# A change to a kernel

A Trainium2 kernel in Tile. Each change is traced through the code before it is run; then its result is given, and at the end why.

## The inputs

From the reference program:

~~~python
D_MODEL = 1024
BATCH = 1
SEQ = 256
DEPTH = 2
HEAD_DIM = 64
Q_BLOCK = 128
MIX_W = 256
N_BRANCH = 4
SB_HEADS = 4
NSA_HEADS = 4
NSA_GATES = 3
CMP_LEN = 32
CMP_STRIDE = 16
SEL_LEN = 64
SEL_TOPK = 16
WINDOW = 512
RET_HEADS = 4
RET_CHUNK = 128
GLA_HEADS = 4
GLA_DK = 32
GLA_DV = 64
GLA_LOWRANK = 16
GLA_TAU = 16.0
GLA_CHUNK = 64
PEER_HEADS = 8
N_KEYS = 128
N_EXPERTS = N_KEYS * N_KEYS
PEER_TOPK = 16
PEER_QDIM = 256
PEER_BLOCK = 128
DN_ALPHA = (2 * DEPTH) ** 0.25
DN_BETA = (8 * DEPTH) ** -0.25
LN_EPS = 1e-5
NEG = -1e30
IN_WIDTHS = (
    MIX_W, MIX_W, MIX_W,
    NSA_HEADS * HEAD_DIM,
    HEAD_DIM, HEAD_DIM, HEAD_DIM, HEAD_DIM, HEAD_DIM, HEAD_DIM,
    NSA_HEADS * NSA_GATES,
    MIX_W, MIX_W, MIX_W, MIX_W,
    GLA_HEADS * GLA_DK, GLA_HEADS * GLA_DK,
    GLA_HEADS * GLA_DV, GLA_HEADS * GLA_DV,
    GLA_LOWRANK,
    N_BRANCH * D_MODEL,
)
IN_TOTAL = sum(IN_WIDTHS)
kernel_name = 'hybrid_sb_nsa_ret_gla_peer_deepnorm'
def setup_inputs(seed: int = 0) -> dict:
    key = jax.random.key(seed)
    ks = jax.random.split(key, 24)
    f32 = jnp.float32
    L = DEPTH
    def nrm(k, shape, scale):
        return jax.random.normal(k, shape, f32) * scale
    return {
        'x': nrm(ks[0], (BATCH, SEQ, D_MODEL), 1.0),
        'ln_in_g': 1.0 + nrm(ks[1], (D_MODEL,), 0.02),
        'ln_in_b': nrm(ks[2], (D_MODEL,), 0.02),
        'w_in': nrm(ks[3], (L, D_MODEL, IN_TOTAL), D_MODEL ** -0.5),
        'nsa_cmp_pos': nrm(ks[4], (L, CMP_LEN, HEAD_DIM), 0.1),
        'nsa_cmp_wk': nrm(ks[5], (L, CMP_LEN * HEAD_DIM, HEAD_DIM), (CMP_LEN * HEAD_DIM) ** -0.5),
        'nsa_cmp_wv': nrm(ks[6], (L, CMP_LEN * HEAD_DIM, HEAD_DIM), (CMP_LEN * HEAD_DIM) ** -0.5),
        'ret_gn_g': 1.0 + nrm(ks[7], (L, MIX_W), 0.02),
        'ret_gn_b': nrm(ks[8], (L, MIX_W), 0.02),
        'gla_w_alpha': nrm(ks[9], (L, GLA_LOWRANK, GLA_HEADS * GLA_DK), GLA_LOWRANK ** -0.5),
        'gla_b_alpha': nrm(ks[10], (L, GLA_HEADS * GLA_DK), 0.1),
        'gla_norm_g': 1.0 + nrm(ks[11], (L, GLA_HEADS * GLA_DV), 0.02),
        'w_branch': nrm(ks[12], (L, N_BRANCH, MIX_W, D_MODEL), DN_BETA * MIX_W ** -0.5),
        'w_out': nrm(ks[13], (L, D_MODEL, D_MODEL), DN_BETA * D_MODEL ** -0.5),
        'ln1_g': 1.0 + nrm(ks[14], (L, D_MODEL), 0.02),
        'ln1_b': nrm(ks[15], (L, D_MODEL), 0.02),
        'peer_wq': nrm(ks[16], (L, D_MODEL, PEER_HEADS * PEER_QDIM), D_MODEL ** -0.5),
        'peer_keys': nrm(ks[17], (L, PEER_HEADS, 2, N_KEYS, PEER_QDIM // 2), (PEER_QDIM // 2) ** -0.5),
        'peer_u': nrm(ks[18], (L, N_EXPERTS, D_MODEL), D_MODEL ** -0.5),
        'peer_v': nrm(ks[19], (L, N_EXPERTS, D_MODEL), DN_BETA * PEER_HEADS ** -0.5),
        'ln2_g': 1.0 + nrm(ks[20], (L, D_MODEL), 0.02),
        'ln2_b': nrm(ks[21], (L, D_MODEL), 0.02),
    }
def setup_inputs(seed=0):
    import zlib
    import numpy as np
    out = dict(_drawn_inputs(seed))
    spreads = {}
    factors = {'nsa_cmp_pos': 5.289,
     'ret_gn_g': 25.381,
     'ret_gn_b': 25.373,
     'gla_w_alpha': 4.853,
     'gla_b_alpha': 8.0,
     'gla_norm_g': 24.595,
     'nsa_cmp_wk': 3.246}
    for name, (base, spread) in spreads.items():
        noise = np.random.default_rng([zlib.crc32(name.encode()), seed]).standard_normal(out[name].shape)
        drawn = base * np.exp(spread * noise) if base else spread * noise
        out[name] = jnp.asarray(drawn.astype(out[name].dtype))
    for name, factor in factors.items():
        out[name] = (out[name] * factor).astype(out[name].dtype)
    return out
~~~

## The kernel

This version passes the check below. Parts that the changes do not touch are left out, as marked.

~~~python
import math
from contextlib import ExitStack, nullcontext
import numpy as np
import concourse.bass as bass
import concourse.tile as tile
from concourse import mybir
from concourse._compat import with_exitstack
F32 = mybir.dt.float32
F32R = mybir.dt.float32r
F16 = mybir.dt.float16
I32 = mybir.dt.int32
U32 = mybir.dt.uint32
# ... lines 13 to 15 left out
PSUM = bass.MemoryType.PSUM
P = 128
S = 256
D = 1024
ND = D // P
# ... lines 21 to 24 left out
NB = 128
RUNS = [16, 8, 5, 4, 3, 2, 2, 2] + [1] * 8
NCAND = sum(RUNS)
# ... lines 28 to 43 left out
def make_consts():
# ... lines 45 to 49 left out
    s_, t_ = i[:, None], i[None, :]
# ... lines 51 to 72 left out
    for h in range(4):
        sl = 2.0 ** (-8.0 * (h + 1) / 4)
        for tb in range(2):
# ... lines 76 to 95 left out
def lay_out(x, ln_in_g, ln_in_b, w_in, nsa_cmp_pos, nsa_cmp_wk, nsa_cmp_wv, ret_gn_g, ret_gn_b,
            gla_w_alpha, gla_b_alpha, gla_norm_g, w_branch, w_out, ln1_g, ln1_b,
            peer_wq, peer_keys, peer_u, peer_v, ln2_g, ln2_b):
    A = lambda v: np.ascontiguousarray(np.asarray(v))
    w_in = A(w_in)
    L = w_in.shape[0]
# ... lines 102 to 109 left out
    wt = w_in[:, :, cols].reshape(L, ND, P, N_T + 32, P).transpose(0, 3, 2, 1, 4)
    c1 = r(512, 256) + r(1932, 256)
    c2 = r(2700, 256) + r(1216, 64) + r(1344, 64) + r(1408, 12) + r(3212, 16)
    wn1 = w_in[:, :, c1].reshape(L, 4, 2, P, 512).transpose(0, 1, 3, 2, 4)
    wn2 = w_in[:, :, c2].reshape(L, 4, 2, P, 412).transpose(0, 1, 3, 2, 4)
    pos = A(nsa_cmp_pos).reshape(L, 16, 2, 64).transpose(0, 2, 3, 1).reshape(L, P, 16)
    wk = A(nsa_cmp_wk).reshape(L, 16, P, 64).transpose(0, 2, 1, 3)
# ... lines 117 to 123 stand in the diff
    consts, masks, small = make_consts()
    d = dict(
# ... lines 126 to 132 stand in the diff
@with_exitstack
def trunk(ctx: ExitStack, tc: tile.TileContext, a: dict, out: bass.AP):
    nc = tc.nc
    L = a["wt"].shape[0]
    mm = nc.tensor.matmul
    act = nc.scalar.activation
    tt = nc.vector.tensor_tensor
    ts = nc.vector.tensor_scalar
    stt = nc.vector.scalar_tensor_tensor
    root = ctx.enter_context(tc.tile_pool(name="root", bufs=1))
    stream = ctx.enter_context(tc.tile_pool(name="stream", bufs=3))
# ... lines 144 to 149 stand in the diff
    identr = small[:, 0:128]
    iota = small[:, 128:256]
    onec = root.tile([P, 1], F32, name="onec")
    nc.vector.memset(onec, 1.0)
# ... lines 154 to 156 left out
    xh = root.tile([P, ND, S], F32R, name="xh")
    xl = root.tile([P, ND, S], F32R, name="xl")
    def bank(name):
        return psr.tile([P, 512], F32, tag="rot", name=name)
    def abank(name):
        return psa.tile([P, 512], F32, tag="att", name=name)
    def two(name):
        return psb[0].tile([P, 2, 512], F32, tag="two", name=name)
    def split(raw, hi, lo, pool=False):
        act(hi, raw, AF.Copy)
        if pool:
            nc.gpsimd.tensor_tensor(lo, raw, hi.bitcast(F32), op=ALU.subtract)
        else:
            last_lo[0] = tt(lo, raw, hi.bitcast(F32), op=ALU.subtract)
    last_lo, last_mm, ln_end = [None], [None], [None]
    def unit(src, shape=(P, D), pool=False, where=None):
        raw = stream.tile(list(shape), F32, tag="raw", name="raw")
        nc.sync.dma_start(raw, src)
        hi = (where or stream).tile(list(shape), F32R, tag="hi", name="hi")
# ... lines 176 to 181 stand in the diff
        return mm(o, al, bh, start=False, stop=stop)
    def tblock(src, o, pool=False, fresh=False):
        hi, lo = unit(src, (P, ND, P), pool)
        if fresh:
            for n, (w, x_) in enumerate(((hi, xh), (lo, xh), (hi, xl))):
                for k in range(ND):
                    last_mm[0] = mm(o, w[:, k, :], x_[:, k, :], start=n == 0 and k == 0, stop=n == 2 and k == ND - 1)
            return
        for k in range(ND):
            last_mm[0] = three(o, hi[:, k, :], lo[:, k, :], xh[:, k, :], xl[:, k, :], k == 0, k == ND - 1)
# ... lines 192 to 196 left out
    def layer_norm(get, g_src, b_src, pool, last=None):
        g = pool.tile([P, D], F32, tag="lng", name="lng", bufs=1)
        b = pool.tile([P, D], F32, tag="lnb", name="lnb", bufs=1)
        for t_, s_ in ((g, g_src), (b, b_src)):
            nc.sync.dma_start(t_, bass.AP(tensor=s_.tensor, offset=s_.offset, ap=[[0, P], [1, D]]))
        def block(tb):
            st = tiny.tile([P, 2, 6], F32, tag="lnst", name="lnst")
# ... lines 204 to 210 left out
            for k in range(2):
# ... lines 212 to 218 left out
                pt = abank("pt")
# ... lines 220 to 233 left out
    def natural(y, parts, first, last, tbs=(0, 1)):
        for tb, half in ((0, None), (1, 0), (1, 1)):
            if tb not in tbs:
                continue
            sl = slice(tb * P, (tb + 1) * P)
            for n, (ah, al, hi, lo) in enumerate(parts):
                for h in ((0, 1) if half is None else (half,)):
                    hs = slice(h * 512, h * 512 + 512)
                    o = y[tb][h]
                    mm(o, ah[:, sl], hi[:, hs], start=first and n == 0, stop=False)
                    mm(o, ah[:, sl], lo[:, hs], start=False, stop=False)
                    mm(o, al[:, sl], hi[:, hs], start=False, stop=last and n == len(parts) - 1)
# ... lines 246 to 255 stand in the diff
            tmp = eb.enter_context(tc.tile_pool(name=f"tmp{l}", bufs=1, reuse_waits="tile"))
            last_exp = [None]
            tc.keep_in_program_order(nc.scalar.preload_act_table_set("natural_log_exp_and_others"))
            def proj_pair(b0, n, dst, scale=1.0, func=AF.Copy):
                o = bank("o_t")
                for j in range(n):
                    tblock(a["wt"][l, b0 + j], o[:, j * S:(j + 1) * S])
                act(dst, o[:, :n * S].rearrange("p (j t) -> p j t", j=n) if n > 1 else o[:, :S], func, scale=scale)
            def new(name, n=2):
# ... lines 265 to 287 stand in the diff
                    act(sg, raw, AF.Sigmoid)
                nc.gpsimd.tensor_tensor(raw, raw, sg, op=ALU.mult)
            def proj(b0, n, nm, scale=1.0):
                t_ = new(nm, n)
                proj_pair(b0, n, t_, scale)
# ... lines 293 to 333 stand in the diff
                obv = ob.rearrange("p (j t) -> p j t", j=2)
                for hb in range(2):
                    z = two("z")
                    for par in range(2):
                        rows = slice(64 * par, 64 * par + 64)
                        mm(z[:, par, 0:256], sbk[rows, hb, 0:128], sbq[rows, hb, :], start=True, stop=True)
                        mm(z[:, par, 256:384], sbk[rows, hb, 128:256], sbq[rows, hb, 128:256], start=False, stop=True, skip_group_check=True)
                    zv = z[:, :, 0:384]
                    e = tmp.tile([P, 2, 384], F32, tag="sbe", name="sbe")
# ... lines 343 to 345 left out
                    sp = tmp.tile([P, 2, 384], F32, tag="sbsp", name="sbsp")
# ... lines 347 to 359 left out
                    for par in range(2):
                        rows = slice(64 * par, 64 * par + 64)
# ... lines 362 to 366 left out
            def nsa():
                blk = []
                for src, nm in ((kc0, "bk"), (vc0, "bv")):
                    b_ = at.tile([P, 16, 15], F32, name=nm)
                    sv = src.rearrange("p (b i j) -> p b i j", b=16, i=8)
                    for j in range(2):
                        rows = slice(64 * j, 64 * j + 64)
# ... lines 374 to 384 left out
                cv = abank("cv")
# ... lines 386 to 399 left out
                for tb in range(2):
                    for h in range(4):
                        base, hb = (h % 2) * 64, h // 2
                        rows = slice(base, base + 64)
# ... lines 404 to 422 left out
                pt = abank("cpt")
# ... lines 424 to 432 left out
                for br, kT in enumerate((ks, kw)):
                    pT = tmp.tile([P, 2, 4, S], F32, tag="w8", name="npT")
                    for tb in range(2):
                        w_ = (tb + 1) * P
                        sc = tmp.tile([P, 4, w_], F32, tag=f"w{2 * tb + 2}", name="nsc")
                        bk = two("nse")
                        bv_ = bk.rearrange("p r (j s) -> p r j s", j=2)
                        for par in range(2):
                            rows = slice(par * 64, par * 64 + 64)
# ... lines 442 to 463 left out
            def finish(n, og, sil_t, gi, bi):
                pt = abank("fpt")
# ... lines 466 to 477 left out
            def retention():
                dc = C("ret").rearrange("p (h t) -> p h t", h=4)
                o = abank("ro")
                ov = o.rearrange("p (b h d) -> p b h d", b=2, h=4)
                for hb in range(2):
                    z = two("rz")
                    for par in range(2):
                        rows = slice(64 * par, 64 * par + 64)
# ... lines 486 to 500 left out
                st = tiny.tile([P, 8, 6], F32, tag="rst", name="rst")
# ... lines 502 to 506 left out
                tt(ogv, ogv, mv[:, :, 0:1].to_broadcast([P, 8, 64]), op=ALU.subtract)
                tt(ogv, ogv, rs[:, :, None].to_broadcast([P, 8, 64]), op=ALU.mult)
                return lambda: finish(2, og.rearrange("p b h d -> p b (h d)"), silr, 0, 1)
            def gla():
                x0 = abank("ga")
                for tb in range(2):
                    sl = slice(tb * P, (tb + 1) * P)
                    mm(x0[:, sl], lrT[:, sl], wal, start=True, stop=False)
                    mm(x0[:, sl], C("ones")[:1, :], bal, start=False, stop=True)
                e = tmp.tile([P, S], F32, tag="gae", name="gae")
                act(e, x0[:, :S], AF.Abs)
                act(e, e, AF.Exp, scale=-1.0)
                act(e, e, AF.Ln, bias=onec)
# ... lines 520 to 526 stand in the diff
                    fa, fb = abank("gfa"), abank("gfb")
                    mm(fa, ls[:, tb, :], T[:, 0:4, :].rearrange("p j t -> p (j t)"), start=True, stop=True)
                    mm(fb[:, 0:384], ls[:, tb, :], T[:, 4:7, :].rearrange("p j t -> p (j t)"), start=True, stop=True)
# ... lines 530 to 541 stand in the diff
                    return ap.rearrange("p (g u r) -> p g u r", u=2, r=1 << j)[:, :, 1, :]
                def level(big, c0, tb, hs, j):
                    m = 1 << j
                    for hi_, h in enumerate(hs):
                        rows = slice(32 * h, 32 * h + 32)
                        mm(big[:, hi_, c0:c0 + 64].rearrange("p (g r) -> p g r", r=m), kf[tb][rows, j, :], upper(qf[tb][rows, j, :], j),
# ... lines 548 to 553 left out
                for hp in range(2):
                    hs = (2 * hp, 2 * hp + 1)
                    for tb in range(2):
                        sl = slice(tb * P, (tb + 1) * P)
                        big = two("big")
                        for hi_, h in enumerate(hs):
                            rows = slice(32 * h, 32 * h + 32)
# ... lines 561 to 569 left out
                    for hi_, h in enumerate(hs):
                        rows = slice(32 * h, 32 * h + 32)
# ... lines 572 to 575 left out
                o = abank("go")
                ov = o.rearrange("p (b h d) -> p b h d", b=2, h=4)
                for h in range(4):
                    vv = lambda sb: v2[:, sb, h * 64:(h + 1) * 64]
                    mm(ov[:, 0, h, :], atts[0][:, h, :], vv(0), start=True, stop=True)
                    mm(ov[:, 1, h, :], atts[1][:, h, :], vv(1), start=True, stop=False)
                    mm(ov[:, 1, h, :], atto[:, h, :], vv(0), start=False, stop=True)
                sq = tmp.tile([P, 8, 64], F32, tag="w2", name="gsq")
                act(sq, o.rearrange("p (g d) -> p g d", g=8), AF.Square)
                ms = tiny.tile([P, 8], F32, tag="gms", name="gms")
                nc.vector.tensor_reduce(ms, sq, axis=AX.X, op=ALU.add)
                ts(ms, ms, 1.0 / 64, None, op0=ALU.mult)
                rs = rsqrt_eps(ms, [P, 8], "gn")
                og = tmp.tile([P, 2, 4, 64], F32, tag="og", name="og2")
# ... lines 590 to 596 stand in the diff
            def load_consts(k):
                o = COFF[GROUPS[k][0]][0]
                w = sum(COFF[n][1] for n in GROUPS[k])
                t_ = at.tile([P, w], F32, name="cs" + k)
                nc.sync.dma_start(t_, a["consts"][:, o:o + w])
                for n in GROUPS[k]:
                    cst[n] = t_[:, COFF[n][0] - o:COFF[n][0] - o + COFF[n][1]]
            C = lambda n: cst[n]
            ident = identr
            load_consts("a")
            wal = at.tile([16, P], F32, name="wal")
            nc.sync.dma_start(wal, a["walpha"][l])
            bal = at.tile([1, P], F32, name="bal")
# ... lines 610 to 612 left out
            chan = at.tile([P, 3, 2], F32, name="chan")
            nc.sync.dma_start(chan, a["chan"][l])
            lrT = at.tile([16, S], F32, name="lrT")
            pl = abank("pl")
            for tb in range(2):
                nc.tensor.transpose(pl[:16, tb * P:(tb + 1) * P], v2[:, tb, 396:412], identr)
            act(lrT, pl[:16, :S], AF.Copy)
            ng = at.tile([P, 2, 12], F32, name="ng")
            act(ng, v2[:, :, 384:396], AF.Exp, scale=-1.0)
            ts(ng, ng, 1.0, None, op0=ALU.add)
            nc.vector.reciprocal(ng, ng)
            end = gla()
# ... lines 625 to 637 stand in the diff
            kv = proj(6, 1, "kv")
            kk = proj(7, 1, "kk")
            halves = {}
            for nm, src, r0 in (("kc0", kv, 0), ("vc0", kv, 64), ("ks", kk, 0), ("kw", kk, 64)):
                t_ = new(nm, 1)
                for q in (0, 64):
                    nc.sync.dma_start(t_[q:q + 64, :], src[r0:r0 + 64, :])
                halves[nm] = t_
# ... lines 646 to 652 left out
            silr = proj(14, 2, "rg")
            end = retention()
            silu(silg)
            silu(silr)
# ... lines 657 to 687 stand in the diff
            Q = NB // 4
            def expert_act(e2, B, pool):
                o = bank("o_u")
                for i in range(2):
                    tblock(a["u"][l, 2 * e2 + i], o[:, i * S:(i + 1) * S], pool and i == 1)
                j = e2 % Q
                act(B[:, 2 * j:2 * j + 2, :], o.rearrange("p (j t) -> p j t", j=2), AF.Gelu)
            with ExitStack() as es2:
                kp = es2.enter_context(tc.tile_pool(name=f"kp{l}", bufs=1, reuse_waits="tile"))
                tv = kp.tile([P, 2, 8, 2, 16], F32, name="tv")
                ti = kp.tile([P, 2, 8, 2, 16], U32, name="ti")
                steps = []
                def advance(budget):
                    with tc.issue_after(last_lo[0].ins):
                        while steps and budget > 0:
                            cost, f = steps.pop(0)
                            budget -= cost
                            f()
                def top16(v_, i_, s_, n, tag):
                    def first():
                        nc.vector.max(v_[:, 0:8], s_)
                        nc.vector.max_index(i_[:, 0:8], v_[:, 0:8], s_)
                    def second():
                        s2 = kp.tile([P, n], F32, tag=tag, name=tag, bufs=2)
                        nc.vector.match_replace(s2, v_[:, 0:8], s_, -3e38)
# ... lines 713 to 742 stand in the diff
                df = kp.tile([P, 16, 2, 16], F32, name="df")
                cv = kp.tile([P, 16, NCAND], F32, name="cv")
                bv = kp.tile([P, 16, 16], F32, name="bv")
                bp = kp.tile([P, 16, 16], U32, name="bp")
                mx = kp.tile([P, 16], F32, name="mx")
                full = lambda n: kp.tile([P, 16, 16], F32, name=n)
                pos, rank, f1, f2 = full("bpf"), full("rank"), full("f1"), full("f2")
                def prep():
                    nc.vector.tensor_copy(tf, ti)
                    tt(df[:, :, :, 1:16], tfv[:, :, :, 1:16], tfv[:, :, :, 0:15], op=ALU.subtract)
                def cand(dst, src, o, a0, na, nb_):
                    return lambda: tt(dst[:, :, o:o + na * nb_].rearrange("p g (i j) -> p g i j", i=na),
                                      src[:, :, 0, a0:a0 + na, None].to_broadcast([P, 16, na, nb_]),
                                      src[:, :, 1, None, 0:nb_].to_broadcast([P, 16, na, nb_]), op=ALU.add)
                steps.append((0.8, prep))
                o = 0
                for a0, na, nb_ in ((0, 1, 16), (1, 1, 8), (2, 1, 5), (3, 1, 4), (4, 1, 3), (5, 3, 2), (8, 8, 1)):
                    steps.append((0.2, cand(cv, tvv, o, a0, na, nb_)))
                    o += na * nb_
                for g in range(16):
                    steps += top16(bv[:, g, :], bp[:, g, :], cv[:, g, :], NCAND, "c2")
                def softmax():
                    nc.vector.tensor_copy(mx, bv[:, :, 0])
                    tt(bv, bv, mx[:, :, None].to_broadcast([P, 16, 16]), op=ALU.subtract)
                    act(bv, bv, AF.Exp)
                    nc.vector.tensor_reduce(mx, bv, axis=AX.X, op=ALU.add)
                    nc.vector.reciprocal(mx, mx)
                    tt(bv, bv, mx[:, :, None].to_broadcast([P, 16, 16]), op=ALU.mult)
                def begin():
                    nc.vector.tensor_copy(pos, bp)
                    nc.vector.tensor_copy(f1, tfv[:, :, 0, 0:1].to_broadcast([P, 16, 16]))
                    nc.vector.tensor_copy(f2, tfv[:, :, 1, 0:1].to_broadcast([P, 16, 16]))
                    nc.vector.tensor_copy(rank, pos)
                def walk(src, acc, at_, diff):
                    def f():
                        d = kp.tile([P, 16, 16], F32, tag="walk", name="walk", bufs=4)
                        stt(d, src, float(at_), diff, op0=ALU.is_ge, op1=ALU.mult)
                        tt(acc, acc, d, op=ALU.add)
                    return f
                def run_of(at_, n):
                    def f():
                        d = kp.tile([P, 16, 16], F32, tag="walk", name="walkr", bufs=4)
                        ts(d, pos, float(at_), float(n), op0=ALU.is_ge, op1=ALU.mult)
                        tt(rank, rank, d, op=ALU.subtract)
                    return f
                def index():
                    g32 = kp.tile([P, S], F32, name="g32")
                    for src, dst in ((f1, i1T), (f2, i2T), (bv, g32)):
                        pt = abank("pt2")
                        for tb in range(2):
                            nc.tensor.transpose(pt[:, tb * P:(tb + 1) * P], src[:, 8 * tb:8 * tb + 8, :].rearrange("p h k -> p (h k)"), identr)
                        act(dst, pt[:, :S], AF.Copy, scale=GSCALE if src is bv else 1.0)
                    nc.vector.tensor_copy(gT[:, 0, :], g32)
                    tt(gT[:, 1, :], g32, gT[:, 0, :], op=ALU.subtract)
                steps.append((0.3, begin))
                wide = lambda k, j: df[:, :, k, j:j + 1].to_broadcast([P, 16, 16])
                st = 0
                for j in range(1, 16):
                    st += RUNS[j - 1]
                    steps.append((0.6, run_of(st, RUNS[j - 1])))
                st = 0
                for j in range(1, 16):
                    st += RUNS[j - 1]
                    steps.append((0.7, walk(pos, f1, st, wide(0, j))))
                steps.append((1.5, softmax))
# ... lines 808 to 815 stand in the diff
                expert_act(e2, B0, False)
                index()
                for e3 in range(e2 + 1, Q):
                    expert_act(e3, B0, False)
            ep2 = es.enter_context(tc.tile_pool(name=f"ep2{l}", bufs=1, reuse_waits="tile"))
            B1 = ep2.tile([P, NB // 2, S], F32, name="B1")
            def spread(t8, half):
                o = abank("o_g2")
                for q in range(2):
                    t0 = 8 * t8 + 4 * q
                    m2 = ep2.tile([P, 4, P], F16, tag="m2", name="m2", bufs=2)
                    me = ep2.tile([P, 4, P // 2], F16, tag="me", name="me", bufs=2)
                    m1 = ep2.tile([P, 2, 4, P // 2], F16, tag="m1", name="m1", bufs=2)
# ... lines 829 to 838 left out
            def spread_to(e2, half):
                for t8 in range(*(min(S // 8, -(-(e * (S // 8)) // (Q - 2))) for e in (e2, e2 + 1))):
                    spread(t8, half)
            for e2 in range(Q):
                expert_act(Q + e2, B1, False)
                spread_to(e2, 0)
            y = accumulators(es, f"pye{l}")
            def outputs(e2s, pool, where):
                parts = []
                for e2 in e2s:
                    ah = pool.tile([P, 2, S], F32R, tag="ah", name="ah")
                    al = pool.tile([P, 2, S], F32R, tag="al", name="al")
                    split((B0, B1)[e2 // Q][:, 2 * (e2 % Q):2 * (e2 % Q) + 2, :], ah, al)
# ... lines 852 to 860 stand in the diff
            es5 = es.enter_context(ExitStack())
            vp = es5.enter_context(tc.tile_pool(name=f"vp{l}", bufs=2))
            for e2 in range(Q):
                outputs([e2], vp, None)
# ... lines 865 to 886 stand in the diff
    nc = _bacc.Bacc("TRN2", target_bir_lowering=False, num_devices=1)
    arrays, args = {}, {}
    for name, v in lay_out(**inputs).items():
        arrays[f"in_{name}_dram"] = v
        args[name] = nc.dram_tensor(f"in_{name}_dram", v.shape, mybir.dt.from_np(v.dtype), kind="ExternalInput").ap()
    out = nc.dram_tensor("out_0_dram", (S, D), F32, kind="ExternalOutput").ap()
# ... lines 893 to 895 left out
    return r.results[0]["out_0_dram"].reshape(1, S, D)
~~~

## The check

Each version is built for the chip and then run in the instruction-level simulator with its race detector on. The run must end, and the outputs must be finite and agree with the reference within bounds. A version can fail by a data race, a semaphore race, a deadlock, NaN or inf, wrong values, a read of memory that it has not written, or a refusal by the build. The simulator fills memory that was never written with NaN and refuses most reads of bytes that still belong to an earlier tile. Tile gives a tile its slot at its first write; tiles of one tag take their slots in the order in which the code first writes them, while other ready work may be reordered; a deadlock over slots is found when the kernel is built.

## Change 1, to the kernel above

~~~diff
--- before.py
+++ after.py
@@ -117,7 +117,8 @@
     wv = A(nsa_cmp_wv).reshape(L, 16, P, 64).transpose(0, 2, 1, 3)
     chan = np.stack([A(ret_gn_g).reshape(L, 2, P), A(ret_gn_b).reshape(L, 2, P),
                      A(gla_norm_g).reshape(L, 2, P)], axis=1).transpose(0, 3, 1, 2)
-    wq = A(peer_wq).reshape(L, ND, P, 16, P).transpose(0, 3, 2, 1, 4)
+    wq = A(peer_wq).reshape(L, ND, P, 16, P).transpose(0, 3, 2, 1, 4)[:, 4:]
+    wq0 = A(peer_wq)[:, :, :512].reshape(L, 4, 2, P, 512).transpose(0, 1, 3, 2, 4)
     keys = A(peer_keys).transpose(0, 4, 1, 2, 3).reshape(L, P, 16, P)
     u = A(peer_u).reshape(L, NB, P, ND, P).transpose(0, 1, 4, 3, 2)
     v = A(peer_v).reshape(L, NB, P, D)
@@ -126,7 +127,7 @@
         x=A(x).reshape(S, D), ln_in_g=A(ln_in_g), ln_in_b=A(ln_in_b), wt=wt, wn1=wn1, wn2=wn2, pos=pos, wk=wk, wv=wv,
         chan=chan, walpha=A(gla_w_alpha), balpha=A(gla_b_alpha).reshape(L, 1, P),
         wbr=A(w_branch).reshape(L, 4, 2, P, D), wout=A(w_out).reshape(L, ND, P, D),
-        ln1_g=A(ln1_g), ln1_b=A(ln1_b), wq=wq, keys=keys, u=u, v=v, ln2_g=A(ln2_g), ln2_b=A(ln2_b),
+        ln1_g=A(ln1_g), ln1_b=A(ln1_b), wq=wq, wq0=wq0, keys=keys, u=u, v=v, ln2_g=A(ln2_g), ln2_b=A(ln2_b),
         consts=consts, masks=masks, small=small,
     )
     return {k: np.ascontiguousarray(a) for k, a in d.items()}
@@ -144,6 +145,10 @@
     psr = ctx.enter_context(tc.tile_pool(name="psr", bufs=2, space=PSUM))
     psa = ctx.enter_context(tc.tile_pool(name="psa", bufs=2, space=PSUM))
     psb = [None]
+    nx = [None, None]
+    def open_nx(l):
+        nx[1] = ExitStack()
+        nx[0] = nx[1].enter_context(tc.tile_pool(name=f"nx{l}", bufs=1, side="right", reuse_waits="tile"))
     tiny = ctx.enter_context(tc.tile_pool(name="tiny", bufs=2))
     small = root.tile([P, 256], F32, name="small")
     nc.sync.dma_start(small, a["small"])
@@ -176,6 +181,17 @@
         lo = (where or stream).tile(list(shape), F32R, tag="lo", name="lo")
         split(raw, hi, lo, pool)
         return hi, lo
+    def ahead(src, w, pool=False):
+        return [unit(src[k2], (P, 2, w), pool and k2 > 1, nx[0] if k2 == 3 else None) for k2 in range(4)]
+    def rows(us, o, w, ks_=(0, 1, 2, 3), tbs=(0, 1)):
+        for tb in tbs:
+            sl = slice(tb * P, (tb + 1) * P)
+            for k2, (hi, lo) in zip(ks_, us):
+                for j in range(2):
+                    k = 2 * k2 + j
+                    mm(o[:, tb, :w], xh[:, k, sl], hi[:, j, :], start=k == 0, stop=False)
+                    mm(o[:, tb, :w], xh[:, k, sl], lo[:, j, :], start=False, stop=False)
+                    last_mm[0] = mm(o[:, tb, :w], xl[:, k, sl], hi[:, j, :], start=False, stop=k == ND - 1)
     def three(o, ah, al, bh, bl, start, stop):
         mm(o, ah, bh, start=start, stop=False)
         mm(o, ah, bl, start=False, stop=False)
@@ -246,10 +262,12 @@
     def accumulators(es, name):
         py = es.enter_context(tc.tile_pool(name=name, bufs=1, space=PSUM, reuse_waits="tile"))
         return [[py.tile([P, 512], F32, name=f"y{tb}{h}") for h in range(2)] for tb in range(2)]
-    def mixing(l):
+    def mixing(l, us):
         with ExitStack() as es:
             mg = es.enter_context(tc.tile_pool(name=f"mg{l}", bufs=1, side="right"))
             mix = mg.tile([P, ND, S], F32, name="mix")
+            mh = mg.tile([P, ND, S], F32R, name="mh")
+            ml = mg.tile([P, ND, S], F32R, name="ml")
             eb = es.enter_context(ExitStack())
             psb[0] = eb.enter_context(tc.tile_pool(name=f"psb{l}", bufs=2, space=PSUM, reuse_waits="tile"))
             at = eb.enter_context(tc.tile_pool(name=f"at{l}", bufs=1, reuse_waits="tile"))
@@ -265,23 +283,14 @@
                 return at.tile([P, n, S] if n > 1 else [P, S], F32, name=name)
             v1 = at.tile([P, 2, 512], F32, name="v1")
             v2 = at.tile([P, 2, 412], F32, name="v2")
-            def nchunk(src, dst, w, guard=False):
-                o2 = two("o_n")
-                for ks_ in ((0, 1), (2, 3)):
-                    us = []
-                    for k2 in ks_:
-                        with tc.issue_after(ln_end[0].ins) if guard and k2 else nullcontext():
-                            us.append(unit(src[l, k2], (P, 2, w)))
-                    for tb in range(2):
-                        sl = slice(tb * P, (tb + 1) * P)
-                        o = o2[:, tb, :w]
-                        for k2, (hi, lo) in zip(ks_, us):
-                            for j in range(2):
-                                k = 2 * k2 + j
-                                mm(o, xh[:, k, sl], hi[:, j, :], start=k == 0, stop=False)
-                                mm(o, xh[:, k, sl], lo[:, j, :], start=False, stop=False)
-                                mm(o, xl[:, k, sl], hi[:, j, :], start=False, stop=k == ND - 1)
-                act(dst, o2[:, :, :w], AF.Copy)
+            def nchunk(src, dst, w, us=None):
+                o = two("o_n")
+                if us:
+                    rows(us, o, w)
+                else:
+                    for ks_ in ((0, 1), (2, 3)):
+                        rows([unit(src[k2], (P, 2, w)) for k2 in ks_], o, w, ks_)
+                act(dst, o[:, :, :w], AF.Copy)
             def silu(raw):
                 sg = tmp.tile([P, 2, S], F32, tag="sg", name="sg")
                 with tc.issue_after(last_exp[0].ins):
@@ -293,41 +302,50 @@
                 return t_
             oT = {}
             def out_split(n, src):
-                hi = at.tile([P, 2, S], F32R, tag="oh", name="oh", bufs=4)
-                lo = at.tile([P, 2, S], F32R, tag="ol", name="ol", bufs=4)
+                hi = at.tile([P, 2, S], F32R, tag="oh", name="oh", bufs=3)
+                lo = at.tile([P, 2, S], F32R, tag="ol", name="ol", bufs=3)
                 split(src, hi, lo)
                 oT[n] = (hi, lo)
             gates = {}
-            def gate_blocks(n):
+            def sigmoid(n):
+                with tc.issue_after(last_exp[0].ins):
+                    act(gates[n], gates[n], AF.Sigmoid)
+            def gate_blocks(n, prev=None):
                 g = at.tile([P, ND, S], F32, tag="gates", name="gates", bufs=2)
                 for j in range(4):
                     o = bank("o_m")
                     for i in range(2):
                         tblock(a["wt"][l, N_T + 8 * n + 2 * j + i], o[:, i * S:(i + 1) * S])
                     act(g[:, 2 * j:2 * j + 2, :], o.rearrange("p (j t) -> p j t", j=2), AF.Copy)
+                    if j == 0 and prev is not None:
+                        sigmoid(prev)
                 gates[n] = g
             first = []
-            def merge(n):
-                with tc.issue_after(last_exp[0].ins):
-                    act(gates[n], gates[n], AF.Sigmoid)
+            def merge(n, following=None):
                 us = [unit(a["wbr"][l, n, c]) for c in range(2)]
+                if following is not None:
+                    sigmoid(following)
                 oh, ol = oT[n]
-                for dp in range(4):
-                    o = bank("o_p")
-                    for i in range(2):
-                        d = 2 * dp + i
+                for d4 in range(2):
+                    o = two("o_p")
+                    for i in range(4):
+                        d = 4 * d4 + i
                         for c in range(2):
                             hi, lo = us[c]
-                            three(o[:, i * S:(i + 1) * S], hi[:, d * P:(d + 1) * P], lo[:, d * P:(d + 1) * P],
+                            three(o[:, i // 2, (i % 2) * S:(i % 2 + 1) * S], hi[:, d * P:(d + 1) * P], lo[:, d * P:(d + 1) * P],
                                   oh[:, c, :], ol[:, c, :], c == 0, c == 1)
-                    ov = o.rearrange("p (j t) -> p j t", j=2)
-                    g_ = gates[n][:, 2 * dp:2 * dp + 2, :]
-                    m_ = mix[:, 2 * dp:2 * dp + 2, :]
-                    if not first:
-                        tt(m_, ov, g_, op=ALU.mult)
-                    else:
-                        tt(g_, ov, g_, op=ALU.mult)
+                    ov = o.rearrange("p r (j t) -> p (r j) t", j=2)
+                    for q in range(2) if n == 2 else (None,):
+                        sl = slice(4 * d4, 4 * d4 + 4) if q is None else slice(4 * d4 + 2 * q, 4 * d4 + 2 * q + 2)
+                        oq = ov if q is None else ov[:, 2 * q:2 * q + 2, :]
+                        g_, m_ = gates[n][:, sl, :], mix[:, sl, :]
+                        if not first:
+                            tt(m_, oq, g_, op=ALU.mult)
+                            continue
+                        tt(g_, oq, g_, op=ALU.mult)
                         (nc.gpsimd.tensor_tensor if n != 2 else tt)(m_, m_, g_, op=ALU.add)
+                        if n == 2:
+                            split(m_, mh[:, sl, :], ml[:, sl, :])
                 first.append(n)
             def stick_breaking():
                 ob = abank("ob")
@@ -520,7 +538,8 @@
                 ls = at.tile([P, 2, P], F32, name="ls")
                 stt(ls.rearrange("p b k -> p (b k)"), x0[:, :S], 0.0, e, op0=ALU.min, op1=ALU.subtract)
                 T = C("glat").rearrange("p (j t) -> p j t", j=9)
-                qf, kf = [], []
+                qkf = [at.tile([P, 2, 8, P], F32, tag="gates", name=nm, bufs=2) for nm in ("qf", "kf")]
+                qf, kf = ([t_[:, tb] for tb in range(2)] for t_ in qkf)
                 for tb in range(2):
                     sl = slice(tb * P, (tb + 1) * P)
                     f = tmp.tile([P, 8, P], F32, tag="w4", name="gf")
@@ -530,12 +549,8 @@
                     mm(fb[:, 384:512], ls[:, tb, :], T[:, 7 + tb, :], start=True, stop=True)
                     act(f[:, 0:4, :], fa.rearrange("p (j t) -> p j t", j=4), AF.Exp)
                     act(f[:, 4:8, :], fb.rearrange("p (j t) -> p j t", j=4), AF.Exp)
-                    q_ = at.tile([P, 8, P], F32, tag="qf", name="qf", bufs=2)
-                    k_ = at.tile([P, 8, P], F32, tag="kf", name="kf", bufs=2)
-                    tt(q_, f, gq[:, None, sl].to_broadcast([P, 8, P]), op=ALU.mult)
-                    tt(k_, f, gk[:, None, sl].to_broadcast([P, 8, P]), op=ALU.mult)
-                    qf.append(q_)
-                    kf.append(k_)
+                    tt(qf[tb], f, gq[:, None, sl].to_broadcast([P, 8, P]), op=ALU.mult)
+                    tt(kf[tb], f, gk[:, None, sl].to_broadcast([P, 8, P]), op=ALU.mult)
                 atts = [at.tile([P, 4, P], F32, name=f"att{tb}") for tb in range(2)]
                 atto = at.tile([P, 4, P], F32, name="atto")
                 def upper(ap, j):
@@ -590,7 +605,7 @@
                 tt(og.rearrange("p b h d -> p (b h) d"), o.rearrange("p (g d) -> p g d", g=8),
                    rs[:, :, None].to_broadcast([P, 8, 64]), op=ALU.mult)
                 return lambda: finish(3, og.rearrange("p b h d -> p b (h d)"), silg, 2, None)
-            nchunk(a["wn2"], v2, 412, True)
+            nchunk(None, v2, 412, us)
             gk = proj(0, 1, "gk")
             gq = proj(1, 1, "gq", 32 ** -0.5)
             cst = {}
@@ -625,13 +640,13 @@
             sbk = proj(2, 2, "sbk")
             sbq = proj(4, 2, "sbq", 0.125)
             load_consts("b")
-            nchunk(a["wn1"], v1, 512)
+            nchunk(a["wn1"][l], v1, 512)
             stick_breaking()
             end_gla = end
             load_consts("c")
             wk = tmp.tile([P, 16, 64], F32, tag="w8", name="wk")
             nc.sync.dma_start(wk, a["wk"][l])
-            wv = at.tile([P, 16, 64], F32, name="wv")
+            wv = tmp.tile([P, 16, 64], F32, tag="w4", name="wv")
             nc.sync.dma_start(wv, a["wv"][l])
             pos = at.tile([P, 16], F32, name="pos")
             nc.sync.dma_start(pos, a["pos"][l])
@@ -657,31 +672,29 @@
             gate_blocks(3)
             with tc.issue_after(last_mm[0].ins):
                 end_gla()
-                end()
             for n, m in ((0, 3), (1, 0), (2, 1)):
-                gate_blocks(n)
-                merge(m)
+                gate_blocks(n, m)
+                if n == 2:
+                    with tc.issue_after(last_mm[0].ins):
+                        end()
+                merge(m, 2 if n == 2 else None)
             merge(2)
             eb.close()
             mg2 = es.enter_context(tc.tile_pool(name=f"mg2{l}", bufs=1, reuse_waits="tile"))
-            mh = mg2.tile([P, ND, S], F32R, name="mh")
-            ml = mg2.tile([P, ND, S], F32R, name="ml")
-            for k in range(4):
-                split(mix[:, 2 * k:2 * k + 2, :], mh[:, 2 * k:2 * k + 2, :], ml[:, 2 * k:2 * k + 2, :])
             y = accumulators(es, f"pyo{l}")
-            wo = es.enter_context(tc.tile_pool(name=f"wo{l}", bufs=ND - 1, reuse_waits="tile"))
+            wo = es.enter_context(tc.tile_pool(name=f"wo{l}", bufs=ND, reuse_waits="tile"))
             ln = layer_norm(residual(y), a["ln1_g"][l], a["ln1_b"][l], mg2)
-            us = [unit(a["wout"][l, k], where=None if k < 1 else wo) for k in range(ND)]
+            us = [unit(a["wout"][l, k], where=wo) for k in range(ND)]
             parts = [(mh[:, k, :], ml[:, k, :], *us[k]) for k in range(ND)]
+            us = ahead(a["wq0"][l], 512)
             for tb in range(2):
                 natural(y, parts, True, True, (tb,))
                 ln(tb)
-    def experts(l, last):
+            return us
+    def experts(l, us, last):
         with ExitStack() as es:
             ep = es.enter_context(tc.tile_pool(name=f"ep{l}", bufs=1, reuse_waits="tile"))
             eb = es.enter_context(ExitStack())
-            bp0 = eb.enter_context(tc.tile_pool(name=f"bp{l}", bufs=1, side="right", reuse_waits="tile"))
-            B0 = bp0.tile([P, NB // 2, S], F32, name="B0")
             i1T = ep.tile([P, S], F16, name="i1T")
             i2T = ep.tile([P, S], F16, name="i2T")
             gT = ep.tile([P, 2, S], F16, name="gT")
@@ -713,30 +726,53 @@
                         nc.vector.max(v_[:, 8:16], s2)
                         nc.vector.max_index(i_[:, 8:16], v_[:, 8:16], s2)
                     return [(0.4 if n > 64 else 0.25, first), (0.6 if n > 64 else 0.35, second)]
+                psx = es2.enter_context(tc.tile_pool(name=f"psx{l}", bufs=1, space=PSUM))
+                o0 = psx.tile([P, 2, 512], F32, name="o_q0")
+                later = []
+                qs, kts = {}, {}
+                def turn(tb):
+                    pt = psx.tile([P, 512], F32, name=f"qt{tb}")
+                    for j in range(4):
+                        nc.tensor.transpose(pt[:, j * P:(j + 1) * P], qn[:, tb, j * P:(j + 1) * P], identr)
+                    act(qs[0][:, tb], pt.rearrange("p (j t) -> p j t", j=4), AF.Copy)
+                def scores(g):
+                    for tb in range(2):
+                        s_ = abank("s")
+                        for j in range(4):
+                            q = qs[0][:, tb, j, :] if g == 0 else qs[g][j // 2][:, j % 2, tb * P:(tb + 1) * P]
+                            mm(s_[:, j * P:(j + 1) * P], q, kts[g][:, j, :], start=True, stop=True)
+                        sc = kp.tile([P, 4, P], F32, tag="sc", name="sc", bufs=8)
+                        act(sc, s_.rearrange("p (j n) -> p j n", j=4), AF.Copy)
+                        for j in range(4):
+                            h, p_ = (4 * g + j) // 2, j % 2
+                            steps.extend(top16(tv[:, tb, h, p_, :], ti[:, tb, h, p_, :], sc[:, j, :], P, "s2"))
+                rows(us, o0, 512)
+                qn = kp.tile([P, 2, 512], F32, name="qn")
+                qs[0] = kp.tile([P, 2, 4, P], F32, name="q0")
+                for tb in range(2):
+                    act(qn[:, tb], o0[:, tb], AF.Copy)
+                later = [lambda: turn(0), lambda: turn(1), lambda: scores(0)]
                 for g in range(4):
-                    kt = kp.tile([P, 4, P], F32, tag="kt", name="kt", bufs=2)
-                    nc.sync.dma_start(kt, a["keys"][l, :, 4 * g:4 * g + 4, :])
-                    sb_ = [abank("s0"), abank("s1")]
-                    for jp in range(2):
+                    kts[g] = kp.tile([P, 4, P], F32, tag="kt", name="kt", bufs=3)
+                    nc.sync.dma_start(kts[g], a["keys"][l, :, 4 * g:4 * g + 4, :])
+                    qs.setdefault(g, [])
+                    for jp in range(2 if g else 0):
                         o = bank("o_q")
                         for i in range(2):
-                            with tc.issue_after(ln_end[0].ins) if g == 0 and (jp or i) else nullcontext():
-                                tblock(a["wq"][l, 4 * g + 2 * jp + i], o[:, i * S:(i + 1) * S], i == 1 and g > 0, g + jp + i == 0)
+                            tblock(a["wq"][l, 4 * (g - 1) + 2 * jp + i], o[:, i * S:(i + 1) * S], i == 1)
+                            if later:
+                                with tc.issue_after(last_mm[0].ins):
+                                    later.pop(0)()
                             advance(1.3)
-                        q = kp.tile([P, 2, S], F32, tag="q", name="q", bufs=2)
+                        q = kp.tile([P, 2, S], F32, tag="q", name="q", bufs=3)
                         act(q, o.rearrange("p (j t) -> p j t", j=2), AF.Copy)
-                        if jp == 0:
-                            q0 = q
-                    with tc.issue_after(last_mm[0].ins):
-                        for j in range(4):
-                            for tb in range(2):
-                                mm(sb_[tb][:, j * P:(j + 1) * P], (q0, q)[j // 2][:, j % 2, tb * P:(tb + 1) * P], kt[:, j, :], start=True, stop=True)
-                    for tb in range(2):
-                        sc = kp.tile([P, 4, P], F32, tag="sc", name="sc", bufs=8)
-                        act(sc, sb_[tb].rearrange("p (j n) -> p j n", j=4), AF.Copy)
-                        for j in range(4):
-                            h, p_ = (4 * g + j) // 2, j % 2
-                            steps += top16(tv[:, tb, h, p_, :], ti[:, tb, h, p_, :], sc[:, j, :], P, "s2")
+                        qs[g].append(q)
+                    if g:
+                        later.append(lambda g=g: scores(g))
+                    else:
+                        nx[1].close()
+                bp0 = eb.enter_context(tc.tile_pool(name=f"bp{l}", bufs=1, side="right", reuse_waits="tile"))
+                B0 = bp0.tile([P, NB // 2, S], F32, name="B0")
                 tf = kp.tile([P, 2, 8, 2, 16], F32, name="tf")
                 tfv = tf.rearrange("p b h s k -> p (b h) s k")
                 tvv = tv.rearrange("p b h s k -> p (b h) s k")
@@ -808,8 +844,11 @@
                 for j in range(1, 16):
                     steps.append((0.7, walk(rank, f2, j, wide(1, j))))
                 e2 = 0
-                while steps:
+                while steps or later:
                     expert_act(e2, B0, e2 % 2 == 0)
+                    if later:
+                        with tc.issue_after(last_mm[0].ins):
+                            later.pop(0)()
                     advance(2.1)
                     e2 += 1
                 assert e2 < Q
@@ -852,9 +891,11 @@
                     for i in range(2):
                         parts.append((ah[:, i, :], al[:, i, :], *unit(a["v"][l, 2 * e2 + i], where=where)))
                 if len(e2s) > 1:
+                    us = None if last is not None else ahead(a["wn2"][l + 1], 412)
                     for tb in range(2):
                         natural(y, parts, False, True, (tb,))
                         ln(tb)
+                    return us
                 else:
                     for n, p_ in enumerate(parts):
                         natural(y, [p_], e2s[0] == 0 and n == 0, False)
@@ -865,22 +906,26 @@
                 spread_to(e2, 1)
             es5.close()
             eb.close()
+            if last is None:
+                open_nx(l + 1)
             vq = es.enter_context(tc.tile_pool(name=f"vq{l}", bufs=4, side="right", reuse_waits="tile"))
             for e2 in range(Q, 2 * Q - 2):
                 outputs([e2], vq, vq)
             ln = layer_norm(residual(y), a["ln2_g"][l], a["ln2_b"][l], vq, last)
-            outputs([2 * Q - 2, 2 * Q - 1], vq, vq)
+            return outputs([2 * Q - 2, 2 * Q - 1], vq, vq)
     with ExitStack() as es0:
         p0 = es0.enter_context(tc.tile_pool(name="p0", bufs=1))
         xin = p0.tile([P, 2, D], F32, name="xin")
         for tb in range(2):
             nc.sync.dma_start(xin[:, tb, :], a["x"][tb * P:(tb + 1) * P, :])
         ln0 = layer_norm(lambda tb, k: xin[:, tb, k * 512:(k + 1) * 512], a["ln_in_g"], a["ln_in_b"], p0)
-        for tb in range(2):
-            ln0(tb)
+        ln0(0)
+        open_nx(0)
+        with tc.issue_after(ln_end[0].ins):
+            us = ahead(a["wn2"][0], 412, True)
+        ln0(1)
     for l in range(L):
-        mixing(l)
-        experts(l, out if l == L - 1 else None)
+        us = experts(l, mixing(l, us), out if l == L - 1 else None)
 def kernel(**inputs):
     import concourse.bacc as _bacc
     from concourse.bass_utils import run_bass_kernel_spmd as _run
~~~

### Trace

1. Hunks in order.
 - `lay_out`: `wq` loses its first 4 blocks of 16; new `wq0`, shape (L,4,128,2,512).
 - `open_nx`: a right-side SBUF pool, bufs=1.
 - `ahead` and `rows`: prefetch of four units (three `hi`/`lo` pairs in `stream`, the fourth in `nx`) and the token-major product.
 - `mixing`: `mh`/`ml` move to `mg`; `nchunk` uses `rows`; `oh`/`ol` bufs 4 to 3; sigmoids move; `merge` uses two-bank tiles; `qf`/`kf` go under tag `gates`; `wv` goes to `tmp` tag `w4`; `end()` is later; `wo` gets 8 bufs.
 - `experts`: `psx` PSUM pool; `o0`, `qn`, `q0`; the list `later` of delayed `turn` and `scores`; `B0` opened later; `while steps or later`.
 - Tail: `outputs` returns `us`; `open_nx(l + 1)`; a new start order.

2. Layout. `wq0[l,k2,p,j,c]` is row (2·k2+j)·128+p, column c. `rows` uses `k = 2 * k2 + j` with `xh[:, k, sl]`, so rows match. Block index `4 * (g - 1) + 2 * jp + i` runs 0..11 for g=1..3, and `[:, 4:]` leaves 12. Consistent.

3. Does `ahead` block on `stream` (bufs=3)? It takes three `hi`/`lo` slots there, and k2=3 lands in `nx`. The fourth `raw` reuses the first slot once its split is done. In `mixing` the `wout` units all take `where=wo`, eight slots for eight units. The next consumer of stream slots is `rows(us, o0, 512)`, before any `tblock`. In the last `outputs`, `parts` is four units in `vq` with bufs=4, and the next consumer is `nchunk(None, v2, 412, us)`, the first work traced in `mixing`. The single `nx` slot pair goes from `wn2` to `wq0` after `nchunk` read it. No cycle appears.

4. Right-side nesting. `nx` opens below `mg`; `mg` closes when `mixing` returns; `nx[1].close()` comes at g=0, then `bp0` opens. After `eb.close()`, `open_nx(l + 1)` precedes `vq`, and `vq` closes first. The last layer opens none. The order is last-in first-out. `ln_end[0].ins` after `ln0(0)` depends on left-out lines and is not judged.

5. SBUF in `mixing`: added 16384 (`mh`, `ml`) + 8192 (`nx`: two tiles of 2·512·4) = 24576 bytes per partition. Removed: 4096 (`oh`, `ol`, one 2048-byte slot each), 4096 (`wv`), 16384 (`qf`, `kf`, two slots of 4096 each) = 24576. `gates` slots stay 8192 bytes. The net is zero.

6. PSUM. `psr` 2 banks + `psa` 2 + `psx` 2+1+1 = 8. The Trainium skill gives eight 2 KiB banks per partition. `o0[:, tb, :512]` fills one bank per tb, with `start` only at k=0, so one tb's clearing cannot reach the other's bank. In `merge`, the second 256-column group of a bank starts only after the first group has stopped; the clear of bits leaves finished data. This closes.

7. Slots of `oh`. Writes come in order 0, 1, 3, 2. The fourth needs a freed slot, such as that of n=3, read by `merge(3)` in the trip n=0. `end()` is traced in trip n=2, after it. Gates: `qf`, `kf`, then 3, 0, 1, 2 over two slots; `gate_blocks(1, 0)` needs the slot of gates 3, read in `merge(3)` just before. Sigmoids: 3, 0, 1 inside `gate_blocks`, 2 inside `merge(1, 2)`, each once. `wv` under `w4` follows `gf`; its readers in `nsa` are left out.

8. Operands of the q0 route. `qn` is written by `act(qn[:, tb], o0[:, tb], AF.Copy)` before `turn` transposes it; `act` evacuates `pt` into `qs[0][:, tb]`. ScalarE may read PSUM and write SBUF. `scores(0)` uses `qs[0][:, tb, j, :]`, dims by tokens, as the other groups do.

9. Run of `later` by hand.
 - Start: [turn0, turn1, scores0].
 - g=1: the first three `tblock`s pop turn0, turn1, scores0; the fourth finds it empty; scores1 is appended.
 - g=2: first `tblock` pops scores1; scores2 is appended at the end.
 - g=3: first `tblock` pops scores2; scores3 is appended after its last `tblock`.
 - The loop ends with `later` = [scores3].

 `kt` (bufs=3): kt3 takes kt0's slot, after scores0. `q` (bufs=3): g=2's second q takes the slot of g=1's first, after scores1. Both close.

10. When do the steps of group 3 enter `steps`? `scores` ends in `steps.extend(top16(...))`, which appends at the tail. Straight-line code after the g loop runs `steps.append((0.8, prep))`, then the `cand` steps, the 16 candidate `top16`s, `begin`, the walks and `softmax`. Only then comes `while steps or later`, whose first trip does `expert_act`, then `later.pop(0)()`, which is scores3. Its 16 step entries therefore stand behind `prep` and behind the last `rank` walk. Before the change, `steps += top16(...)` for g=3 ran inside the g loop, ahead of `prep`.

11. What `prep` reads. Group 3 has h = (12+j)//2 = 6, 7, so `ti[:, tb, 6:8]` and `tv[:, tb, 6:8]` are written only by those tail steps. Groups 0..2 supply 24 `top16`s costing 0.4+0.6 each, 24 in total. Ten `advance(1.3)` calls with steps present spend at least 13, so at most about 11 of that cost remains. `advance(2.1)` pops from the front, so `prep` is reached within about six trips. It runs `nc.vector.tensor_copy(tf, ti)` over the whole of `ti`, heads 6 and 7 included. Nothing has written those bytes of this `kp` tile. `cand` then reads `tvv` for all 16 groups, with the same hole.

12. Can scheduling mend it? Dependencies follow the traced order: the later `max_index` into `ti` is a write after `prep`'s read, so the edge holds the write back. No reorder puts the write first. The hole exists on every schedule and already in layer 0.

13. Does the build stop earlier? `assert e2 < Q`: total cost is 32 + 0.8 + 1.4 + 9.6 + 0.3 + 9 + 10.5 + 1.5 + 10.5 = 75.6; less 13 leaves 62.6, at 2.1 or more per trip at most 30 trips, below 32. It holds. `index()` after the loop is legal too.

14. Weighing. The certain fault is `prep` reading `ti` for heads 6 and 7 before scores3's steps fill them. `kp` is a new pool, so these bytes are either never written or remain an earlier tile's; the checked read meets that before any NaN or wrong expert index could reach the output. The forecast is a refused read of unwritten or foreign bytes at `tensor_copy(tf, ti)` in layer 0. NaN or wrong values would be the secondary forms.

Verdict before the run: it reads memory that it has not written, or goes out of bounds (chance of passing: 3 in 100).

### Result

The version read memory that it had not written, or went out of bounds.

~~~text
RuntimeError: Attempt to read data for sbuf tensor ti_3017 (id: 362) accessed memory that's potentially conflicting with
  - lnb_2776 (line 215, id: 315)
~~~

## Trying a fix

Steps 10 and 11 found this fault. `ti_3017` (id 362) is the tile that `prep` copies whole; `lnb_2776` (id 315, line 215) is the earlier tile left under its unwritten heads. A repair must queue group 3's steps before `prep`, yet keep `scores(3)` behind an expert block.

~~~diff
--- before.py
+++ after.py
@@ -791,4 +791,9 @@
                                       src[:, :, 0, a0:a0 + na, None].to_broadcast([P, 16, na, nb_]),
                                       src[:, :, 1, None, 0:nb_].to_broadcast([P, 16, na, nb_]), op=ALU.add)
+                expert_act(0, B0, True)
+                with tc.issue_after(last_mm[0].ins):
+                    later.pop(0)()
+                assert not later
+                advance(2.1)
                 steps.append((0.8, prep))
                 o = 0
@@ -844,10 +849,7 @@
                 for j in range(1, 16):
                     steps.append((0.7, walk(rank, f2, j, wide(1, j))))
-                e2 = 0
-                while steps or later:
+                e2 = 1
+                while steps:
                     expert_act(e2, B0, e2 % 2 == 0)
-                    if later:
-                        with tc.issue_after(last_mm[0].ins):
-                            later.pop(0)()
                     advance(2.1)
                     e2 += 1
~~~

After the g loop `later` holds only `scores(3)`. It now runs behind `expert_act(0, ...)`, and its 16 entries join `steps` before `prep`, so all of `tv` and `ti` is written first. The eight `sc` tiles fit `bufs=8`, and the trip count stays within the bound of 30, below 32. The risk left is a second fault hidden by the early stop, in the handover of `us` to layer 1 or in left-out lines. Chance of passing: 85 in 100.

The patched version passed the check.

The run confirms that `scores(3)` fills its heads before `prep` copies them. The patched version was not run on a chip. The patch cures the fault: the entries join `steps` before `prep`, while `scores(3)` is still traced behind one expert block, as in the change, and the other steps keep their order among themselves. It hard-wires a single delayed call, which its assert guards. Calling `scores(3)` straight after the g loop would also queue its entries before `prep`, but without that delay; this was not run.

## Why change 1 failed

A list of steps that is popped from the front is also the program order, and Tile takes its dependencies from that order. In straight-line code a read traced before its write is never made to wait for it. Steps 10 to 12 of the trace show this from the code, and the refusal of foreign bytes comes from the message.

The original kernel also appended `prep` in straight-line code. There `steps += top16(...)` ran for all four groups inside the g loop, before `prep`.

A chip would be harmed (not run): `tf` and `cv` would take leftover bytes for two of the eight heads, so wrong experts and weights would follow.

The trace in hindsight. The forecast before the first run was right in its main form, a refused read. Step 10 decided it, and step 11 gave the read; both hold.

Recounted: 10 of the 12 `advance(1.3)` calls find steps. Each pops 3 entries, 15.0 in cost all told, so 18 of the first 48 entries (9.0) remain, inside the stated bounds of 13 and 11. `prep` comes up in the fourth trip, within the stated six. The total of 75.6 and the bound of 30 trips, below the 32 of `Q`, also hold.

Step 7's order 0, 1, 3, 2 and its `wv` readers rested partly on left-out lines, and step 4 left `ln_end` unjudged. The patched version keeps those lines, so its pass settles them for the check only.

To carry over. When a change delays the call that appends work to a queue, list the queue's final order and check that every consumer, queued or not, still stands behind the producers that the delayed call adds.
